# A change to a kernel

A Trainium2 kernel in Tile. Each change is traced through the code before it is run; then its result is given, and at the end why.

## The inputs

From the reference program:

~~~python
D_MODEL = 1024
BATCH = 1
SEQ = 512
DEPTH = 2
CHUNK = 128
N_MIXERS = 2
N_SGU_LAYERS = (DEPTH + 1) // 2
N_RET_LAYERS = DEPTH // 2
EPS = 1e-6
SGU_WIDTH = D_MODEL
SGU_GROUPS = 8
SGU_GROUP_DIM = SGU_WIDTH // SGU_GROUPS
RET_HEADS = 4
RET_QK_DIM = D_MODEL // RET_HEADS
RET_V_DIM = 2 * D_MODEL // RET_HEADS
RET_QK_WIDTH = RET_HEADS * RET_QK_DIM
RET_V_WIDTH = RET_HEADS * RET_V_DIM
RET_IN_WIDTH = 2 * RET_QK_WIDTH + 2 * RET_V_WIDTH
ROPE_BASE = 10000.0
FFN_HIDDEN = -(-8 * D_MODEL // (3 * 256)) * 256
kernel_name = "hybrid_sgu_retention_trunk"
_drawn_inputs = setup_inputs
def setup_inputs(seed: int = 0) -> dict:
    key = jax.random.key(seed)
    ks = jax.random.split(key, 16)
    f32 = jnp.float32
    def nrm(k, shape, scale):
        return jax.random.normal(k, shape, f32) * scale
    na, nb = N_SGU_LAYERS, N_RET_LAYERS
    x = jax.random.normal(ks[0], (BATCH, SEQ, D_MODEL), f32)
    positions = jnp.broadcast_to(jnp.arange(SEQ, dtype=jnp.int32), (BATCH, SEQ))
    return {
        "x": x,
        "positions": positions,
        "mix_norm_g": 1.0 + nrm(ks[1], (DEPTH, D_MODEL), 0.02),
        "ffn_norm_g": 1.0 + nrm(ks[2], (DEPTH, D_MODEL), 0.02),
        "final_norm_g": 1.0 + nrm(ks[3], (D_MODEL,), 0.02),
        "sgu_w_in": nrm(ks[4], (na, D_MODEL, 2 * SGU_WIDTH), D_MODEL ** -0.5),
        "sgu_w_s": nrm(ks[5], (na, SGU_GROUPS, CHUNK, CHUNK), CHUNK ** -0.5),
        "sgu_b_s": 1.0 + nrm(ks[6], (na, SGU_GROUPS, CHUNK), 0.02),
        "sgu_ln_g": 1.0 + nrm(ks[7], (na, SGU_WIDTH), 0.02),
        "sgu_ln_b": nrm(ks[8], (na, SGU_WIDTH), 0.02),
        "sgu_w_out": nrm(ks[9], (na, SGU_WIDTH, D_MODEL), SGU_WIDTH ** -0.5),
        "ret_w_in": nrm(ks[10], (nb, D_MODEL, RET_IN_WIDTH), D_MODEL ** -0.5),
        "ret_gn_g": 1.0 + nrm(ks[11], (nb, RET_V_WIDTH), 0.02),
        "ret_w_out": nrm(ks[12], (nb, RET_V_WIDTH, D_MODEL), RET_V_WIDTH ** -0.5),
        "ffn_w_gu": nrm(ks[13], (DEPTH, D_MODEL, 2 * FFN_HIDDEN), D_MODEL ** -0.5),
        "ffn_w_down": nrm(ks[14], (DEPTH, FFN_HIDDEN, D_MODEL), FFN_HIDDEN ** -0.5),
    }
def setup_inputs(seed=0):
    import zlib
    import numpy as np
    out = dict(_drawn_inputs(seed))
    spreads = {}
    factors = {'ffn_norm_g': 2.939,
     'final_norm_g': 3.003,
     'sgu_b_s': 3.881,
     'sgu_ln_g': 5.808,
     'sgu_ln_b': 6.458,
     'ret_gn_g': 7.015}
    for name, (base, spread) in spreads.items():
        noise = np.random.default_rng([zlib.crc32(name.encode()), seed]).standard_normal(out[name].shape)
        drawn = base * np.exp(spread * noise) if base else spread * noise
        out[name] = __import__('jax').numpy.asarray(drawn.astype(out[name].dtype))
    for name, factor in factors.items():
        out[name] = (out[name] * factor).astype(out[name].dtype)
    return out
~~~

## The kernel

This version passes the check below. Parts that the changes do not touch are left out, as marked.

~~~python
from contextlib import ExitStack
import concourse.bass as bass
import concourse.tile as tile
from concourse import mybir
from concourse.masks import make_identity
from concourse._compat import with_exitstack
F32 = mybir.dt.float32
F32R = mybir.dt.float32r
I32 = mybir.dt.int32
AF = mybir.ActivationFunctionType
ALU = mybir.AluOpType
PSUM = bass.MemoryType.PSUM
P = 128
T = 512
D = 1024
NC = T // P
KD = D // P
FF = 2816
KF = FF // P
HEADS = 4
GROUPS = 8
WAKE = 5
PREP = 5
FETCH = 8
ADD = 8
STEP = 3
LOAD = 3
HIGH = 6
SUM = 7
N_GEN = 38
N_TMP = 5
L6 = 0
L4 = 0
EPS = 1e-6
INV2PI = 0.15915494309189535
TWOPI = 6.283185307179586
def inv2pi_parts():
    parts, rest, bit = [], INV2PI_EXACT, 14
    for _ in range(5):
        whole = rest >> (EXACT_BITS - bit)
        parts.append(float(whole) * 2.0 ** -bit)
        rest -= whole << (EXACT_BITS - bit)
        bit += 12
    return parts
EXACT_BITS = 96
INV2PI_EXACT = 0x28BE60DB9391054A7F09D5F4
class Job:
    def __init__(self, run, steps=(), work=True):
        self.run, self.steps, self.work = run, list(steps), work
class Chain:
    going = []
    def __init__(self, *steps):
        self.steps = list(steps)
        self.step()
        Chain.going.append(self)
    def step(self):
        if self.steps:
            self.steps.pop(0)()
    def finish(self):
        while self.steps:
            self.step()
    @staticmethod
    def all_step():
        going, Chain.going = Chain.going, []
        for c in going:
            c.step()
        Chain.going = [c for c in going + Chain.going if c.steps]
def pipeline(jobs):
    weighted = [j for j in jobs if j.steps]
    leads = sorted({n for j in weighted for n, _ in j.steps})
    at = dict.fromkeys(leads, 0)
    done = 0
    for job in jobs:
        for n in leads if done else leads[::-1]:
            while at[n] < min(len(weighted), done + n):
                for m, step in weighted[at[n]].steps:
                    if m == n:
                        step()
                at[n] += 1
        if job.steps:
            done += 1
        if job.work:
            Chain.all_step()
        job.run()
@with_exitstack
def trunk(ctx, tc, x, positions, mix_g, ffn_g, fin_g, sgu_w_in, sgu_w_s, sgu_b_s, sgu_ln_g, sgu_ln_b,
          sgu_w_out, ret_w_in, ret_gn_g, ret_w_out, ffn_w_gu, ffn_w_down, invf, decay, out):
    nc = tc.nc
    const = ctx.enter_context(tc.tile_pool(name="const", bufs=1))
    xpool = ctx.enter_context(tc.tile_pool(name="xpool", bufs=1))
    gen = ctx.enter_context(tc.tile_pool(name="gen", bufs=N_GEN))
    xp = ctx.enter_context(tc.tile_pool(name="xp", bufs=2))
    tmp = ctx.enter_context(tc.tile_pool(name="tmp", bufs=N_TMP))
    small = ctx.enter_context(tc.tile_pool(name="small", bufs=2))
    psp = ctx.enter_context(tc.tile_pool(name="psp", bufs=1, space=PSUM))
    W2 = 2 * T
    H = T // 2
    def G(name, dtype=F32, shape=(P, 2, T)):
        return gen.tile(list(shape), dtype, tag="g", name=name)
    def XT(name, shape=(P, KD, T)):
        return xp.tile(list(shape), F32R, tag="x", name=name)
    def TMP(name):
        return tmp.tile([P, T], F32, tag="t", name=name)
    ps_free = [0, 1, 2, 3]
    ps_held = []
    def PS(name, shape=(P, 2, T)):
        s = ps_free.pop(0)
        t = psp.tile(list(shape), F32, tag=f"ps{s}", name=name)
        ps_held.append((t, s))
        return t
    def done(*tiles):
        for t in tiles:
            i = next(i for i, (u, _) in enumerate(ps_held) if u is t)
            ps_free.append(ps_held.pop(i)[1])
    def f32(t):
        return t.bitcast(F32)
    jobs = []
    def then(fn, work=False):
        jobs.append(Job(fn, work=work))
    late = []
    def late_one():
        if late:
            late.pop(0)()
    ident = const.tile([P, P], F32, name="ident")
    make_identity(nc, ident)
    ones = const.tile([P, P], F32, name="ones")
    nc.gpsimd.memset(ones, 1.0)
    eps = const.tile([P, 1], F32, name="eps")
    nc.gpsimd.memset(eps, EPS)
    onesr = const.tile([P, P], F32R, name="onesr")
    nc.vector.tensor_copy(onesr, ones)
    nc.scalar.activation(const.tile([P, 1], F32, name="first"), ones[:, 0:1], AF.Gelu_apprx_tanh)
    wake = PS("wake")
    for _ in range(WAKE):
        nc.tensor.matmul(wake[:, 0, 0:P], ones, ones, start=True, stop=True)
    done(wake)
    rows_in = {}
    def load_rows(queue, name, *srcs):
        n = sum(w.shape[0] * w.shape[1] for w in srcs) // P
        rows_in[name] = const.tile([n, P], F32, name=f"{name}_rows")
        r = 0
        for w in srcs:
            k = w.shape[0] * w.shape[1] // P
            queue.dma_start(rows_in[name][r:r + k], w.rearrange("l (m p) -> (l m) p", p=P))
            r += k
    def rows_to_cols(name):
        n = rows_in[name].shape[0]
        ps = PS(f"{name}_ps")
        nc.tensor.transpose(ps[:, 0, 0:n], rows_in[name], ident[0:n, 0:n])
        cols = const.tile([P, n], F32, name=f"{name}_cols")
        nc.vector.tensor_copy(cols, ps[:, 0, 0:n])
        done(ps)
        return lambda m: cols[:, m:m + 1]
    def fetch_tile(name, w, k0, nk, slices):
        wr = G(f"wr_{name}")
        c = 0
        for c0, n in slices:
            src = w[k0 * P:(k0 + nk) * P, c0:c0 + n].rearrange("(a p) n -> p a n", p=P)
            nc.sync.dma_start(wr[:, 0:nk, c:c + n], src)
            c += n
        return wr
    def halves(src, name, nk=2, cols=None):
        wh, wl = G(f"wh_{name}", F32R), G(f"wl_{name}", F32R)
        h, l, s = wh[:, 0:nk, :], wl[:, 0:nk, :], src[:, 0:nk, :]
        def high():
            if cols is None:
                nc.scalar.activation(h, s, AF.Copy)
            else:
                for a in range(nk):
                    nc.scalar.activation(h[:, a, :], s[:, a, :], AF.Copy, scale=cols[a])
        def low():
            if cols is None:
                nc.vector.tensor_tensor(l, s, f32(h), ALU.subtract)
            else:
                for a in range(nk):
                    nc.vector.scalar_tensor_tensor(l[:, a, :], s[:, a, :], cols[a], f32(h[:, a, :]), ALU.mult, ALU.subtract)
        return (wh, wl), high, low
    class Weights:
        def __init__(self, name, w, k0, slices, col_of=None):
            self.name, self.w, self.k0, self.slices = name, w, k0, slices
            self.cols = None if col_of is None else [col_of(k0 + a) for a in range(2)]
        def fetch(self):
            self.raw = fetch_tile(self.name, self.w, self.k0, 2, self.slices)
        def high(self):
            (self.h, self.l), high, self.low = halves(self.raw, self.name, 2, self.cols)
            high()
        def job(self, run):
            return Job(run, [(FETCH, self.fetch), (HIGH, self.high), (PREP, lambda: self.low())])
    def three(o, ah, al, bh, bl, start, stop):
        nc.tensor.matmul(o, ah, bh, start=start, stop=False, skip_group_check=True)
        nc.tensor.matmul(o, ah, bl, start=False, stop=False, skip_group_check=True)
        nc.tensor.matmul(o, al, bh, start=False, stop=stop, skip_group_check=True)
    xn = {}
    X = xpool.tile([P, NC, D], F32, name="X")
    def project_t(name, w, slices, evac, col_of=None, halves=False, mid=None):
        ws = [Weights(f"{name}_{kp}", w, 2 * kp, slices, col_of) for kp in range(KD // 2)]
        ps = []
        def run(kp, t0, t1):
            if not ps:
                ps.extend(PS(f"ps_{name}_{i}") for i in range(2))
            for m in range(4):
                o = ps[m // 2][:, m % 2, t0:t1]
                for a in range(2):
                    k = 2 * kp + a
                    sl = slice(m * P, (m + 1) * P)
                    first = k == 0 and (t1 == T)
                    three(o, ws[kp].h[:, a, sl], ws[kp].l[:, a, sl], xn["h"][:, k, t0:t1], xn["l"][:, k, t0:t1],
                          first, k == KD - 1)
        for kp in range(KD // 2):
            if halves:
                jobs.append(ws[kp].job(lambda kp=kp: run(kp, H, T)))
                if kp in (0, 2):
                    then(late_one)
            else:
                jobs.append(ws[kp].job(lambda kp=kp: run(kp, 0, T)))
            if mid and kp in mid:
                then(mid[kp])
        rest = []
        if halves:
            for kp in range(KD // 2):
                rest.append(Job(lambda kp=kp: run(kp, 0, H)))
                if mid and ("h", kp) in mid:
                    rest.append(Job(mid["h", kp], work=False))
        rest.append(Job(lambda: (evac(ps), done(*ps)), work=False))
        if not halves:
            jobs.extend(rest)
        return rest
    def project_n(name, w, slices, evac, col_of=None):
        ws = [Weights(f"{name}_{kp}", w, 2 * kp, slices, col_of) for kp in range(KD // 2)]
        ps = []
        def run(kp):
            if not ps:
                ps.extend(PS(f"ps_{name}_{i}") for i in range(2))
            for c in range(NC):
                natural_step(ps[c // 2][:, c % 2, :], c, kp, (ws[kp].h, ws[kp].l))
        for kp in range(KD // 2):
            jobs.append(ws[kp].job(lambda kp=kp: run(kp)))
        then(lambda: (evac(ps), done(*ps)))
    def natural_step(o, c, kp, w):
        wh, wl = w
        for a in range(2):
            k = 2 * kp + a
            sl = slice(c * P, (c + 1) * P)
            three(o, xn["h"][:, k, sl], xn["l"][:, k, sl], wh[:, a, :], wl[:, a, :], k == 0, k == KD - 1)
    ORDER = ("P1", "P7", "P6", "Q4", "P5", "P2", "P3")
    LATER = ("P1", "P7", "P6", "P2", "P5", "Q4", "P3")
    BLOCKS = {"P1": ("11",), "P7": ("22", "12"), "P6": ("22", "12", "11"), "Q4": ("22", "12", "11", "21"),
              "P5": ("12", "11"), "P2": ("21",), "P3": ("22",)}
    FROM = {"P6": "P7", "Q4": "P6"}
    def seven(name, w, groups, c1, c2, A, evac, mid=None, look=3, turned=False, order=ORDER, dma=(), onto=(),
              between=()):
        later = {"P6": L6, "Q4": L4} if "P6" in onto else {}
        steps = [(g, s, min(2, len(up) - s)) for g, (up, low) in enumerate(groups) for s in range(0, len(up), 2)]
        chain = {"P1": "X", "P7": "Y", "P6": "X", "Q4": "Y", "P5": "X", "P2": "Z", "P3": "X"}
        asks = [(p, g) for p in order for g in range(len(groups))]
        raw = {}
        parts = {}
        acc = {}
        def source(b, g, s, nk):
            k0 = groups[g][int(b[0]) - 1][s]
            c0 = (c1, c2)[int(b[1]) - 1]
            return w[k0 * P:(k0 + nk) * P, c0:c0 + T].rearrange("(a p) n -> p a n", p=P)
        def load(p, b, g, s, nk):
            raw[p, b, g, s] = G(f"wr_{name}_{p}{b}_{g}_{s}")
            nc.sync.dma_start(raw[p, b, g, s][:, 0:nk, :], source(b, g, s, nk))
        def add(p, b, g, s, nk):
            nc.gpsimd.dma_start(raw[p, 0, g, s][:, 0:nk, :], source(b, g, s, nk), accum_op=ALU.add)
        def fetch(p, g, s, nk):
            bs = BLOCKS[p]
            def first():
                load(p, bs[0], g, s, nk)
                raw[p, 0, g, s] = raw[p, bs[0], g, s]
            def second(b):
                return lambda: load(p, b, g, s, nk)
            if p in dma:
                n = len(bs) - 1
                return [(ADD + STEP * (n - 1) + LOAD, first)] + [
                    (ADD + STEP * (n - 1 - i), lambda b=b: add(p, b, g, s, nk)) for i, b in enumerate(bs[1:])]
            if p in FROM:
                return [(FETCH, second("21"))] if p == "Q4" and p not in onto else []
            if p == "P5":
                return [(FETCH, first)]
            return [(FETCH, first)] + [(FETCH, second(b)) for b in bs[1:]]
        def prepare(p, g, s, nk):
            lows = {}
            def plus(a, b):
                a, b = raw[a][:, 0:nk, :], raw[b][:, 0:nk, :]
                nc.vector.tensor_tensor(a, a, b, ALU.add)
            def total():
                if p in FROM:
                    raw[p, 0, g, s] = raw[FROM[p], 0, g, s]
                if p == "P7":
                    plus((p, 0, g, s), (p, "12", g, s))
                elif p == "P5":
                    plus((p, 0, g, s), ("P1", "11", g, s))
                elif p == "P6" and p not in onto:
                    plus((p, 0, g, s), ("P1", "11", g, s))
                elif p == "Q4" and p not in onto:
                    plus((p, 0, g, s), (p, "21", g, s))
            def high():
                parts[p, g, s], high_, lows[0] = halves(raw[p, 0, g, s], f"{name}_{p}_{g}_{s}", nk)
                high_()
            def low():
                lows[0]()
                for q in onto:
                    if FROM[q] == p:
                        add(p, BLOCKS[q][-1], g, s, nk)
            return ([] if p in dma else [(SUM, total)]) + [(HIGH, high), (PREP, low)]
        opens = ("P1", "P7", "P2")
        closes = ("Q4", "P2", "P3")
        chain = {"P1": "X", "P7": "Y", "P6": "X", "Q4": "Y", "P5": "X", "P2": "Z", "P3": "X"}
        def matmuls(p, g, s, nk, c):
            o = acc[chain[p]]
            ah, al = A(p, g)
            wh, wl = parts[p, g, s]
            cs = slice(c * P, (c + 1) * P)
            first = p in opens and (g, s) == steps[0][0:2]
            last = p in closes and (g, s, nk) == steps[-1]
            if not turned:
                for a in range(nk):
                    three(o[:, c, :], ah[:, s + a, cs], al[:, s + a, cs], wh[:, a, :], wl[:, a, :],
                          first and a == 0, last and a == nk - 1)
                return
            for m in (2 * c, 2 * c + 1):
                ms = slice(m * P, (m + 1) * P)
                for a in range(nk):
                    three(o[:, m, :], wh[:, a, ms], wl[:, a, ms], ah[:, s + a, :], al[:, s + a, :],
                          first and a == 0 and m == 2 * c, last and a == nk - 1)
        def run(i):
            p, (g, s, nk) = order[i // len(steps)], steps[i % len(steps)]
            if p in opens and i % len(steps) == 0:
                acc[chain[p]] = PS(f"{chain[p]}_{name}", (P, 4, H) if turned else (P, 2, T))
            if s == 0:
                j = asks.index((p, g))
                for q in asks[j:j + look]:
                    A(*q, ask=True)
            n = i % len(steps)
            if p != order[-1]:
                for c in range(2):
                    matmuls(p, g, s, nk, c)
                if n == len(steps) - 1:
                    evac(p, acc, None)
                    if p in closes:
                        done(acc[chain[p]])
            elif n < len(steps) - 2:
                for c in range(2):
                    matmuls(p, g, s, nk, c)
            elif n == len(steps) - 1:
                for c in range(2):
                    for st_ in steps[-2:]:
                        matmuls(p, *st_, c)
                    evac(p, acc, c)
                done(acc["X"])
            if mid and (p, n) in mid:
                mid[p, n]()
        for i in range(len(order) * len(steps)):
            p, st_ = order[i // len(steps)], steps[i % len(steps)]
            jobs.append(Job(lambda i=i: run(i), [(n - later.get(p, 0), step) for n, step in fetch(p, *st_) + prepare(p, *st_)]))
            if p == order[0] and i % len(steps) == len(steps) - 1:
                jobs.extend(between)
    def rows(k0, n):
        return [(list(range(k0, k0 + n // 2)), list(range(k0 + n // 2, k0 + n)))]
    def combos(name, quarter, sizes):
        made = {}
        sums = {}
        def new(n, g, dtype=F32):
            return G(f"{name}_{n}_{g}", dtype, (P, 4, H))[:, 0:sizes[g], :]
        def summed(n, g, a, b, op, dst=None):
            sums[n, g] = new(n, g) if dst is None else sums[dst, g]
            nc.vector.tensor_tensor(sums[n, g], a, b, op)
        def A(p, g, ask=False):
            if (p, g) not in made:
                sign = -1.0 if p in ("P5", "P3") else 1.0
                h, l = new(f"{p}h", g, F32R), new(f"{p}l", g, F32R)
                def src():
                    if p in ("P1", "Q4", "P2"):
                        return quarter(g, *{"P1": (0, 0), "Q4": (1, 1), "P2": (0, 1)}[p])
                    return sums[{"P7": "S3", "P6": "S2", "P5": "S1", "P3": "S2"}[p], g]
                def total():
                    if p == "P7":
                        summed("S3", g, quarter(g, 0, 0), quarter(g, 1, 0), ALU.subtract)
                    elif p == "P6":
                        summed("S1", g, quarter(g, 1, 0), quarter(g, 1, 1), ALU.subtract)
                        summed("S2", g, sums["S1", g], quarter(g, 0, 0), ALU.subtract)
                    elif p == "P3":
                        summed("S4", g, sums["S2", g], quarter(g, 0, 1), ALU.add, "S2")
                def high():
                    nc.scalar.activation(h, src(), AF.Copy, scale=sign)
                def low():
                    if sign == 1.0:
                        nc.vector.tensor_tensor(l, src(), f32(h), ALU.subtract)
                    else:
                        nc.vector.scalar_tensor_tensor(l, src(), sign, f32(h), ALU.mult, ALU.subtract)
                made[p, g] = Chain(*([total] if p in ("P7", "P6", "P3") else []), high, low), (h, l)
            chain, hl = made[p, g]
            if not ask:
                chain.finish()
            return hl
        return A
    def into_x(name, w, groups, A, ready=None, mid=None, look=3, halves=(0, 1)):
        norm = chunk_norm(name, ready) if ready else None
        def plus(i, j, ps, op, cs=(0, 1)):
            c0 = 2 * halves[i]
            q = X[:, c0 + cs[0]:c0 + cs[-1] + 1, j * T:(j + 1) * T]
            nc.vector.tensor_tensor(q, q, ps[:, cs[0]:cs[-1] + 1, :], op)
        def evac(p, acc, c):
            if p == "P1":
                t, q = G(f"s1_{name}"), X[:, 2 * halves[0]:2 * halves[0] + 2, 0:T]
                Chain(lambda: nc.scalar.activation(t, acc["X"], AF.Copy), lambda: nc.vector.tensor_tensor(q, q, t, ALU.add))
            elif p == "P7":
                plus(1, 1, acc["Y"], ALU.subtract)
            elif p == "P6":
                plus(1, 0, acc["X"], ALU.add)
            elif p == "Q4":
                plus(1, 0, acc["Y"], ALU.add)
                if norm:
                    norm(3, 0)
                    norm(2, 0)
            elif p == "P5" and norm:
                for k in (1, 0):
                    plus(1, 1, acc["X"], ALU.subtract, (k,))
                    norm(2 + k, 1)
            elif p == "P5":
                plus(1, 1, acc["X"], ALU.subtract)
            elif p == "P2":
                plus(0, 0, acc["Z"], ALU.add)
                if norm:
                    norm(0, 0)
                    norm(1, 0)
            elif norm:
                plus(0, 1, acc["X"], ALU.subtract, (c,))
                norm(c, 1)
            elif c == 1:
                plus(0, 1, acc["X"], ALU.subtract)
        mid = dict(mid or {})
        n = sum((len(up) + 1) // 2 for up, low in groups)
        if norm:
            for at in (("P2", n - 2), ("P2", n - 1)):
                mid[at] = late_one
        if n > 2:
            seven(name, w, groups, 0, T, A, evac, mid, look, dma=("P7",), onto=("P6", "Q4"))
        else:
            seven(name, w, groups, 0, T, A, evac, mid, look, order=LATER, dma=("P7", "P5"), onto=("Q4",))
    def last_rows(name, w, raws, ready, mid=None):
        where = [(r, a) for r, (get, ks) in enumerate(raws) for a in range(len(ks))]
        tiles = [k for get, ks in raws for k in ks]
        kt = len(where)
        hl = {}
        ps = {}
        def left(r, i):
            if (r, i) not in hl:
                get, ks = raws[r]
                h, l = (G(f"{name}_{q}{r}_{i}", F32R, (P, 4, H))[:, 0:len(ks), :] for q in "hl")
                src = get(i)[:, 0:len(ks), :]
                nc.scalar.activation(h, src, AF.Copy)
                nc.vector.tensor_tensor(l, src, f32(h), ALU.subtract)
                hl[r, i] = h, l
            return hl[r, i]
        ws = {(kp, j): Weights(f"{name}_{kp}_{j}", w, tiles[2 * kp], ((j * T, T),), None)
              for kp in range(kt // 2) for j in range(2)}
        def step(kp, j, c):
            if c not in ps:
                ps[c] = PS(f"ps_{name}_{c}")
            for a in range(2):
                k = 2 * kp + a
                r, i = where[k]
                h, l = left(r, c // 2)
                cs = slice((c % 2) * P, (c % 2 + 1) * P)
                wt = ws[kp, j]
                three(ps[c][:, j, :], h[:, i, cs], l[:, i, cs], wt.h[:, a, :], wt.l[:, a, :], k == 0, k == kt - 1)
        n_all = kt // 2 - 2
        for kp in range(n_all):
            for j in range(2):
                t = ws[kp, j]
                jobs.append(t.job(lambda kp=kp, j=j: [step(kp, j, c) for c in (3, 2, 1, 0)]))
                if mid and (kp, j) in mid:
                    then(mid[kp, j])
        norm = chunk_norm(name, ready)
        def chunk(c, kps, js):
            for j in js:
                for kp in kps:
                    step(kp, j, c)
        def add(c, j=None):
            if j is None:
                nc.vector.tensor_tensor(X[:, c, :], X[:, c, :], ps[c].rearrange("p j n -> p (j n)"), ALU.add)
            else:
                xj = X[:, c, j * T:(j + 1) * T]
                nc.vector.tensor_tensor(xj, xj, ps[c][:, j, :], ALU.add)
            if c > 0 or j == 1:
                done(ps[c])
            norm(c, j)
        def start(kp, j):
            left(where[2 * kp][0], 1)
            step(kp, j, 3)
            left(where[2 * kp][0], 0)
        ends = list(range(n_all, kt // 2))
        for j in range(2):
            for kp in ends:
                t = ws[kp, j]
                jobs.append(t.job(lambda kp=kp, j=j: start(kp, j)))
        then(lambda: add(3))
        for c in (2, 1, 0):
            then(lambda c=c: chunk(c, ends, (0,)), True)
            if c == 0:
                then(lambda: add(0, 0))
            if c < 2:
                then(late_one)
            then(lambda c=c: chunk(c, ends, (1,)), True)
            then(lambda c=c: add(c, 1 if c == 0 else None))
    def rsqrt_cols(src, n, scale, name):
        def new(q, bufs=2):
            return small.tile([P, n], F32, tag=f"{q}{n}", name=f"{q}_{name}", bufs=bufs)
        a = new("ra")
        nc.vector.tensor_scalar(a, src, scale, EPS, ALU.mult, ALU.add)
        i = small.tile([P, n], I32, tag=f"ri{n}", name=f"ri_{name}", bufs=2)
        nc.vector.tensor_scalar(i, a.bitcast(I32), 1, None, ALU.logical_shift_right)
        y = new("ry", 4)
        nc.vector.tensor_scalar(y.bitcast(I32), i, -1.0, float(0x5F3759DF), ALU.mult, ALU.add)
        for s in range(3):
            t, u, z = new("rt"), new("ru"), new("ry", 4)
            nc.vector.tensor_tensor(t, y, y, ALU.mult)
            nc.vector.scalar_tensor_tensor(u, t, -0.5, a, ALU.mult, ALU.mult)
            nc.vector.scalar_tensor_tensor(z, u, 1.5, y, ALU.add, ALU.mult)
            y = z
        return y
    def rows_of(cols, dst, name):
        ch = small.tile([P, NC], F32R, tag="ch", name=f"ch_{name}")
        nc.vector.tensor_copy(ch, cols)
        cl = small.tile([P, NC], F32R, tag="cl", name=f"cl_{name}")
        nc.vector.tensor_tensor(cl, cols, f32(ch), ALU.subtract)
        ps = PS(f"rp_{name}")
        for i, part in enumerate((ch, cl)):
            dg = tmp.tile([P, NC, P], F32R, tag="t", name=f"dg{i}_{name}")
            nc.vector.tensor_tensor(
                dg, ident[:, None, :].to_broadcast([P, NC, P]), f32(part)[:, :, None].to_broadcast([P, NC, P]), ALU.mult)
            nc.tensor.matmul(ps[:, 0, :], onesr, dg.rearrange("p c t -> p (c t)"), start=(i == 0), stop=(i == 1))
        nc.vector.tensor_copy(dst, ps[:, 0, :])
        done(ps)
    def gain_tile(name, g):
        t = G(name, F32, (P, D))
        nc.sync.dma_start(t, g.to_broadcast([P, D]))
        return t
    def chunk_norm(name, ready):
        ss = small.tile([P, NC], F32, tag="ss", name=f"ss_{name}")
        part = small.tile([P, 2 * NC], F32, tag="ss0", name=f"ss0_{name}")
        def norm(c, j=None):
            if j is None:
                sq = G(f"sq_{name}_{c}", F32, (P, D))
                nc.scalar.activation(sq, X[:, c, :], AF.Square, accum_out=ss[:, c:c + 1])
            else:
                sq = TMP(f"sq_{name}_{c}_{j}")
                both = part[:, 2 * c:2 * c + 2]
                nc.scalar.activation(sq, X[:, c, j * T:(j + 1) * T], AF.Square, accum_out=both[:, j:j + 1])
                if j == 0:
                    return
                nc.vector.tensor_tensor(ss[:, c:c + 1], both[:, 0:1], both[:, 1:2], ALU.add)
            ready(c, norm_factor(ss[:, c:c + 1], D, f"{name}_{c}"))
        return norm
    def norm_factor(ss, n, name):
        k = ss.shape[1]
        a, root, r, t, u, z = (small.tile([P, k], F32, tag=f"nf{k}{i}", name=f"nf{i}_{name}", bufs=4) for i in range(6))
        nc.scalar.activation(root, ss, AF.Sqrt, scale=1.0 / n, bias=eps)
        nc.vector.tensor_scalar(a, ss, 1.0 / n, EPS, ALU.mult, ALU.add)
        nc.vector.reciprocal(r, root)
        nc.vector.tensor_tensor(t, r, a, ALU.mult)
        nc.vector.tensor_tensor(t, t, r, ALU.mult)
        nc.vector.tensor_scalar(u, t, -0.5, 1.5, ALU.mult, ALU.add)
        nc.vector.tensor_tensor(z, u, r, ALU.mult)
        return z
    def turn(c, src, name):
        ps = PS(f"xT_{name}_{c}", (P, KD, P))
        for k in range(KD):
            nc.tensor.transpose(ps[:, k, :], src[:, k * P:(k + 1) * P], ident)
        if xn.get("name") != name:
            xn.update(name=name, h=XT(f"XH_{name}"), l=XT(f"XL_{name}"))
        cs = slice(c * P, (c + 1) * P)
        nc.scalar.activation(xn["h"][:, :, cs], ps, AF.Copy)
        nc.vector.tensor_tensor(xn["l"][:, :, cs], ps, f32(xn["h"][:, :, cs]), ALU.subtract)
        return ps
    def normed(name, g, more=None):
        gt = []
        def ready(c, r):
            if not gt:
                gt.append(gain_tile(f"g_{name}", g))
            xs = G(f"xs_{name}_{c}", F32, (P, D))
            nc.vector.scalar_tensor_tensor(xs, X[:, c, :], r, gt[0], ALU.mult, ALU.mult)
            def turn_late():
                with tc.high_priority():
                    ps = turn(c, xs, name)
                    if more is not None:
                        more(c, ps)
                done(ps)
            late.append(turn_late)
        return ready
    XR = {}
    def raw_copy(name):
        def copy(c, ps):
            if (name, c // 2) not in XR:
                XR[name, c // 2] = [G(f"xr_{name}_{c // 2}_{j}", F32, (P, 4, H)) for j in range(2)]
            cs = slice((c % 2) * P, (c % 2 + 1) * P)
            for j in range(2):
                nc.scalar.activation(XR[name, c // 2][j][:, :, cs], ps[:, 4 * j:4 * j + 4, :], AF.Copy)
        return copy
    def xA(name):
        made = {}
        def qr(i, j):
            return XR[name, 1 - i][j]
        s1 = []
        def A(p, g=0, ask=False):
            if p in ("P1", "P2", "Q4"):
                i, j = {"P1": (1, 0), "P2": (1, 1), "Q4": (0, 1)}[p]
                return tuple(xn[q][:, 4 * j:4 * j + 4, i * H:(i + 1) * H] for q in "hl")
            if p not in made:
                sign = -1.0 if p in ("P5", "P3") else 1.0
                h, l = (G(f"x{p}{q}_{name}", F32R, (P, 4, H)) for q in "hl")
                if p == "P6":
                    A("P5")
                elif p == "P3":
                    A("P6")
                s = G(f"x{p}_{name}", F32, (P, 4, H)) if p in ("P7", "P5") else s1[0]
                if p == "P5":
                    s1.append(s)
                def total():
                    a, b, op = {"P7": (qr(0, 0), qr(1, 0), ALU.subtract), "P5": (qr(1, 0), qr(1, 1), ALU.subtract),
                                "P6": (s, qr(0, 0), ALU.subtract), "P3": (s, qr(0, 1), ALU.add)}[p]
                    nc.vector.tensor_tensor(s, a, b, op)
                def high():
                    nc.scalar.activation(h, s, AF.Copy, scale=sign)
                def low():
                    nc.vector.scalar_tensor_tensor(l, s, sign, f32(h), ALU.mult, ALU.subtract)
                made[p] = Chain(total, high, low), (h, l)
            chain, hl = made[p]
            if not ask:
                chain.finish()
            return hl
        return A
    fin = []
    def finish(c, r):
        if not fin:
            fin.append(gain_tile("g_fin", fin_g[None, :]))
        for j in range(2):
            js = slice(j * T, (j + 1) * T)
            o = TMP(f"o{c}_{j}")
            nc.vector.scalar_tensor_tensor(o, X[:, c, js], r, fin[0][:, js], ALU.mult, ALU.mult)
            nc.sync.dma_start(out[c * P:(c + 1) * P, js], o)
    ss2 = small.tile([P, NC], F32, tag="ss2", name="ss2", bufs=1)
    w_in = sgu_w_in[0]
    def load_x(c):
        for j in range(2):
            nc.sync.dma_start(X[:, c, j * T:(j + 1) * T], x[c * P:(c + 1) * P, j * T:(j + 1) * T])
    def square_in(c):
        sq = G(f"xq{c}", F32, (P, D))
        if c == 0:
            nc.vector.scalar_tensor_tensor(sq, X[:, c, :], 1.0, X[:, c, :], ALU.mult, ALU.mult, accum_out=ss2[:, c:c + 1])
        else:
            nc.scalar.activation(sq, X[:, c, :], AF.Square, accum_out=ss2[:, c:c + 1])
# ... lines 657 to 675 left out
        for kp in range(i + 1):
# ... lines 677 to 682 left out
    st = [small.tile([P, 2, nc.vector.BN_STATS_DIM], F32, tag=f"bn{c}", name=f"bn{c}", bufs=1) for c in range(NC)]
    def activate_v(j, ps):
        for i in range(2):
            v[i][j] = G(f"v{i}_{j}")
            for a in range(2):
                c = 2 * i + a
                nc.scalar.activation(v[i][j][:, a, :], ps[i][:, a, :], AF.Gelu_apprx_tanh, scale=rc[:, c:c + 1])
                nc.vector.bn_stats(st[c][:, j, :], v[i][j][:, a, :])
    then(lambda: (activate_v(0, vps), done(*vps)))
    cos_t = [None]
    sin_t = [None]
    CS = const.tile([P, 2, T], F32, name="CS")
    def rotary_tables():
        pos = tmp.tile([P, T], I32, tag="t", name="pos")
        nc.sync.dma_start(pos, positions.to_broadcast([P, T]))
        inv = const.tile([P, 1], F32, name="inv")
# ... lines 699 to 710 left out
        def frac(t, o):
            n_terms[0] += 1
            n = tmp.tile([P, T], I32, tag="t", name=f"turn{n_terms[0]}")
            nc.vector.tensor_copy(n, t)
            nc.vector.tensor_tensor(o, t, n, ALU.subtract)
            return o
        def times(t, part, plus=None):
            n_terms[0] += 1
            o = TMP(f"turns{n_terms[0]}")
            if plus is None:
                nc.vector.tensor_scalar(o, t, part, None, ALU.mult)
            else:
                nc.vector.scalar_tensor_tensor(o, t, part, plus, ALU.mult, ALU.add)
            return o
# ... lines 725 to 744 left out
    def gn_col(m):
        return gain_col(m)
    def lng_col(g):
        return gain_col(16 + g)
    def lnb_col(g):
        return gain_col(24 + g)
# ... lines 751 to 755 left out
    R = G("R0")[:, 0, :]
    def prepare_mix():
        ps = PS("wsT", (P, GROUPS, P))
        for g in range(GROUPS):
            nc.tensor.transpose(ps[:, g, :], wsn[:, g, :], ident)
        nc.vector.tensor_copy(wst, ps)
        done(ps)
        nc.gpsimd.affine_select(
            out=wst, in_=wst, compare_op=ALU.is_ge, fill=0.0, base=0,
            pattern=[[0, GROUPS], [1, P]], channel_multiplier=-1)
    def prepare_bias():
        ps = PS("rowsum", (P, GROUPS, P))
        for j in range(2):
            nc.tensor.matmul(ps[:, 4 * j:4 * j + 4, :], ones, wst[:, 4 * j:4 * j + 4, :], start=True, stop=True)
        for g in range(GROUPS):
            nc.vector.scalar_tensor_tensor(add_b[:, g, :], ps[:, g, :], lnb_col(g), add_b[:, g, :], ALU.mult, ALU.add)
        done(ps)
    def normalize_v():
        mv = small.tile([P, NC, 2], F32, tag="mv", name="mv", bufs=1)
        for c in range(NC):
            nc.vector.bn_aggr(mv[:, c, :], st[c].rearrange("p j s -> p (j s)"))
        rs = rsqrt_cols(mv[:, :, 1], NC, 1.0, "ln")
        for j in range(2):
            for c in range(NC):
                vc = v[c // 2][j][:, c % 2, :]
                nc.vector.tensor_scalar(vc, vc, mv[:, c, 0:1], rs[:, c:c + 1], ALU.subtract, ALU.mult)
    def after_v1(ps):
        rows_of(rc, R, "n0")
        activate_v(1, ps)
        normalize_v()
        prepare_mix()
    rotary = rotary_tables()
    def turn_tables():
        next(rotary, None)
# ... lines 790 to 792 left out
    def gate_u(j, ps):
        yq[j] = [G(f"y{j}_{i}", F32, (P, 4, H)) for i in range(2)]
        for i in range(4):
            g = 4 * j + i
            t = TMP(f"ur{g}")
            nc.vector.tensor_tensor(t, ps[i // 2][:, i % 2, :], R, ALU.mult)
            u = TMP(f"u{g}")
            nc.scalar.activation(u, t, AF.Gelu_apprx_tanh)
            for h in range(2):
                hs = slice(h * H, (h + 1) * H)
                nc.vector.tensor_tensor(yq[j][h][:, i, :], u[:, hs], mx[g // 2][:, g % 2, hs], ALU.mult)
# ... lines 804 to 823 left out
    def feed_forward(l, ready):
# ... lines 825 to 829 left out
        def hidden(u, i):
            gates[u].finish()
            return hq[u][i]
        xparts = xA(f"f{l}")
        def first_evac(ps):
            sl = G(f"silu{l}_l")
            nc.scalar.activation(sl, ps[0], AF.Silu)
            e = G(f"hf{l}")
            nc.vector.tensor_tensor(e, sl, ps[1], ALU.mult)
            first.append(e)
        def gather():
            he.extend([[G(f"he{l}_{a}_{i}", F32, (P, 4, H)) for i in range(2)] for a in range(2)])
            for a in range(2):
                for i in range(2):
                    nc.scalar.activation(he[a][i][:, 2, :], first[0][:, a, i * H:(i + 1) * H], AF.Copy)
        def unit(u, mid=None, between=()):
            st_ = {}
            def copy(key, src):
                st_[key] = G(f"{key}_{l}_{u}", F32, (P, 4, H))
                nc.scalar.activation(st_[key], src, AF.Copy)
            def product(i, r, g, parts):
                for ms, part in parts:
                    dst = he[part][i][:, 0:2, :] if u == 4 else hq[u][i][:, ms, :]
                    nc.vector.scalar_tensor_tensor(dst, r[:, ms, :], -1.0, g[:, ms, :], ALU.mult, ALU.mult)
            def evac(p, acc, c):
# ... lines 855 to 871 left out
                elif p == "P3":
                    product(1, acc["X"], st_["s1"], [(slice(2 * c, 2 * c + 2), c)])
            seven(f"gu{l}_{u}", w, rows(0, KD), u * T, FF + u * T, xparts, evac, mid, turned=True, order=LATER, dma=("P7",), onto=("Q4",),
                  between=between)
        t = [list(range(4 * u, 4 * u + 4)) for u in range(5)]
        A = [combos(f"h{l}_0", lambda g, i, j: hidden(j, 1 - i), (4,)),
             combos(f"h{l}_1", lambda g, i, j: he[j][i][:, 0:3, :] if g else hidden(2 + j, i), (4, 3))]
        rest = project_t(f"gl{l}", w, ((20 * P, 2 * P), (FF + 20 * P, 2 * P)), first_evac, halves=True,
                  mid={("h", 0): lambda: xparts("P5", ask=True), ("h", 1): lambda: xparts("P7", ask=True), ("h", 2): lambda: xparts("P6", ask=True),
                       ("h", 3): lambda: xparts("P3", ask=True)})
        unit(0, between=rest)
        unit(1, {("P2", 1): lambda: A[0]("P1", 0, ask=True), ("P5", 0): lambda: A[0]("P7", 0, ask=True), ("P3", 1): lambda: A[0]("P6", 0, ask=True)})
        into_x(f"dn{l}_0", ffn_w_down[l], [(t[0], t[1])], A[0], halves=(1, 0))
        unit(2, {**{(p, 0): turn_tables for p in LATER}, ("P3", 1): turn_tables} if l == 0 else None)
        unit(3)
        unit(4, {("P2", 1): lambda: A[1]("P1", 0, ask=True), ("P5", 0): lambda: A[1]("P7", 0, ask=True), ("P3", 1): lambda: A[1]("P6", 0, ask=True)})
        into_x(f"dn{l}_1", ffn_w_down[l], [(t[2], t[3]), ([16, 17, 20], [18, 19, 21])], A[1], ready, look=5)
    feed_forward(0, normed("r", mix_g[1:2], raw_copy("r")))
    xparts = xA("r")
    rw = ret_w_in[0]
    zq = [[None, None] for _ in range(HEADS)]
    def rotate(ps, name):
        cb = CS[:, 0:1, :].to_broadcast([P, 2, T])
        sb = CS[:, 1:2, :].to_broadcast([P, 2, T])
        tc_, ts_ = G(f"tc_{name}"), G(f"ts_{name}")
        nc.vector.tensor_tensor(tc_, ps, cb, ALU.mult)
        nc.vector.tensor_tensor(ts_, ps, sb, ALU.mult)
        def rest():
            nc.vector.tensor_tensor(tc_[:, 0, :], tc_[:, 0, :], ts_[:, 1, :], ALU.subtract)
            nc.vector.tensor_tensor(tc_[:, 1, :], tc_[:, 1, :], ts_[:, 0, :], ALU.add)
        h, l = G(f"{name}h", F32R), G(f"{name}l", F32R)
        return (h, l), (rest, lambda: nc.scalar.activation(h, tc_, AF.Copy),
                        lambda: nc.vector.tensor_tensor(l, tc_, f32(h), ALU.subtract))
    OFF = (0, 512, 0, 896)
    def head(hd):
        st_ = {}
        ready = []
        def after_qk(ps):
            dec = TMP(f"dec{hd}")
            nc.sync.dma_start(dec, decay[hd])
            q, k = rotate(ps[0], f"q{hd}"), rotate(ps[1], f"k{hd}")
            st_["qk"] = [dec, q, k]
        def rotated(i):
            hl, steps = st_["qk"][1 + i]
            st_["qk"][1 + i] = hl, Chain(*steps)
        def ready_to_score():
            st_["s"] = [(G(f"{n}{hd}", F32R, (P, W2)), const.tile([P, H], F32R, tag=n, name=f"{n}2_{hd}")) for n in ("sh", "sl")]
# ... lines 919 to 965 left out
        def values():
# ... lines 967 to 969 left out
            ss = small.tile([P, NC], F32, tag="oss", name=f"oss{hd}")
# ... lines 971 to 987 left out
        def turn_z():
            for i in (1, 0):
                zq[hd][i] = G(f"z{hd}_{i}", F32, (P, 4, H))
                ps = PS(f"zT{hd}_{i}", (P, 4, H))
                for m in range(4):
                    for a in range(2):
                        nc.tensor.transpose(ps[:, m, a * P:(a + 1) * P], st_["g", i][:, a, m * P:(m + 1) * P], ident)
                for m in range(4):
                    nc.scalar.activation(zq[hd][i][:, m, :], ps[:, m, :], AF.Copy, scale=gn_col(4 * hd + m))
                done(ps)
        def first(mid):
            return project_t(f"qk{hd}", rw, ((hd * 256, 256), (D + hd * 256, 256)), after_qk, halves=(hd == 0), mid=mid)
        def second(mid=None, between=()):
            seven(f"vg{hd}", rw, rows(0, KD), 2 * D + hd * T, 4 * D + hd * T, xparts, evac,
                  {("P7", 0) if hd == 0 else ("P1", 1): lambda: rotated(0), ("P7", 1): lambda: rotated(1),
                   ("P2", 1): lambda: (ready_to_score(), scores(0), scores(1)),
                   ("P5", 1): lambda: (scores(2), scores(3)), **(mid or {})}, order=LATER, dma=("P7", "P5"), onto=("Q4",),
                  between=between)
            if hd < 3:
                then(values)
        return first, second, turn_z, values
    outA = combos("z", lambda g, i, j: zq[2 * g + j][i], (4, 4))
# ... lines 1010 to 1021 left out
    feed_forward(1, finish)
    pipeline(jobs)
_INS = ["x", "positions", "mix_norm_g", "ffn_norm_g", "final_norm_g", "sgu_w_in", "sgu_w_s", "sgu_b_s", "sgu_ln_g",
        "sgu_ln_b", "sgu_w_out", "ret_w_in", "ret_gn_g", "ret_w_out", "ffn_w_gu", "ffn_w_down"]
def _constants():
    import numpy as np
    half = 128
    invf = (1.0 / (10000.0 ** (np.arange(half) / half))).astype(np.float32).reshape(half, 1)
    log_gamma = np.log1p(-(2.0 ** (-5.0 - np.arange(HEADS)))).astype(np.float32).astype(np.float64)
    diff = (np.arange(T)[None, :] - np.arange(P)[:, None]).astype(np.float64)
    table = np.where(diff >= 0, np.exp(log_gamma[:, None, None] * np.maximum(diff, 0.0)), 0.0) / 16.0
    return {"invf": invf, "decay": table.astype(np.float32)}
def kernel(**inputs):
# ... lines 1035 to 1042 left out
    args = [nc.dram_tensor(n, a.shape, mybir.dt.from_np(a.dtype), kind="ExternalInput").ap() for n, a in arrays.items()]
    args.append(nc.dram_tensor("out_0", (T, D), F32, kind="ExternalOutput").ap())
# ... lines 1045 to 1049 left out
~~~

## The check

Each version is built for the chip and then run in the instruction-level simulator with its race detector on. The run must end, and the outputs must be finite and agree with the reference within bounds. A version can fail by a data race, a semaphore race, a deadlock, NaN or inf, wrong values, a read of memory that it has not written, or a refusal by the build. The simulator fills memory that was never written with NaN and refuses most reads of bytes that still belong to an earlier tile. Tile gives a tile its slot at its first write; tiles of one tag take their slots in the order in which the code first writes them, while other ready work may be reordered; a deadlock over slots is found when the kernel is built. The race detector takes semaphore waits and drains, with what follows from them, as order. Queue order serves between TensorE's matmuls and transposes, except in the row-tile case below; on another engine it does not order a compute instruction's write after an earlier compute instruction's read, whatever the distance. It also counts as data races, when nothing orders them, two engines on one PSUM bank and 32-partition quadrant, reads included; two matmuls from different row tiles of one tiling mode into one bank and quadrant; and two Pool instructions in which different Q7 cores both read or both write the same 16 partitions, the cores being counted from each operand's start partition. A wait on an engine's compute instruction covers its earlier compute instructions. Most reads of SBUF or PSUM bytes last written under another tensor's name are refused, padding included.

## Change 1, to the kernel above

~~~diff
--- before.py
+++ after.py
@@ -31,6 +31,7 @@
 N_TMP = 5
 L6 = 0
 L4 = 0
+KP0 = 0
 EPS = 1e-6
 INV2PI = 0.15915494309189535
 TWOPI = 6.283185307179586
@@ -209,7 +210,7 @@
         for kp in range(KD // 2):
             if halves:
                 jobs.append(ws[kp].job(lambda kp=kp: run(kp, H, T)))
-                if kp in (0, 2):
+                if kp == KP0:
                     then(late_one)
             else:
                 jobs.append(ws[kp].job(lambda kp=kp: run(kp, 0, T)))
@@ -332,7 +333,7 @@
                 acc[chain[p]] = PS(f"{chain[p]}_{name}", (P, 4, H) if turned else (P, 2, T))
             if s == 0:
                 j = asks.index((p, g))
-                for q in asks[j:j + look]:
+                for q in asks[j:j + (1 if between and i == 0 else look)]:
                     A(*q, ask=True)
             n = i % len(steps)
             if p != order[-1]:
@@ -356,8 +357,11 @@
         for i in range(len(order) * len(steps)):
             p, st_ = order[i // len(steps)], steps[i % len(steps)]
             jobs.append(Job(lambda i=i: run(i), [(n - later.get(p, 0), step) for n, step in fetch(p, *st_) + prepare(p, *st_)]))
-            if p == order[0] and i % len(steps) == len(steps) - 1:
-                jobs.extend(between)
+            if between and p == order[0]:
+                if i == 0:
+                    then(late_one)
+                if i == len(steps) - 1:
+                    jobs.extend(between)
     def rows(k0, n):
         return [(list(range(k0, k0 + n // 2)), list(range(k0 + n // 2, k0 + n)))]
     def combos(name, quarter, sizes):
~~~

### Trace

1. The hunks:
 - `KP0 = 0` is a new constant.
 - `project_t`: `late_one` follows only kp 0 instead of kp 0 and 2. It touches when a `turn` writes `xn` (pool `xp`), an `XR` tile (tag `g`) and a PSUM slot.
 - `seven.run`: at `i == 0` with a non-empty `between`, one ask is made instead of `look`. It touches tag `g` tiles of `xA`.
 - `seven` job list: with `between`, a `late_one` follows job 0. `jobs.extend(between)` stays after the last step of the first product.

2. Which turns are in `late`? With ORDER in `into_x`, `norm(2 + k, 1)` for k in (1, 0) queues chunks 3, 2; P2 steps n-2 and n-1 pop them. P3 queues 0, then 1. In `last_rows`, `ready` comes as 3, 2, 1, 0, and pops after the first halves of c=1 and c=0 take 3 and 2. Two turns remain either way, for columns 0..255. Now one pops after kp 0, the other after P1 job 0.

3. Is a half-transposed `xn` read too soon? `run(kp, H, T)` reads columns 256..511, from turns 3 and 2. `rows(0, KD)` gives up = 0..3 and low = 4..7, so steps are s=0 and s=2. P1 in `xA` is (i, j) = (1, 0): `xn[q][:, 0:4, 256:512]`, again chunks 2 and 3. The job order is P1 step 0, `late_one`, P1 step 1, `rest`. `rest` runs `run(kp, 0, H)`, after both turns have written. Closed by that order.

4. Would an ask reach `XR` before the last turn? P7's `total` reads `qr(0, 0)` and `qr(1, 0)`, hence `XR[name, 1]` and `XR[name, 0]`; the latter's columns 128..255 come from chunk 1, or 0..127 if chunk 0 is last. The old look of 3 at i=0 would have read them too early, giving unwritten bytes. The new slice `asks[0:1]` is P1 alone, which makes no chain. In `feed_forward` the next asks are `("h", 0)` P5, then P7, P6, P3, all after the turn. Where no mid asks, P7 at i=2 asks with look 3, also after it.

5. Does the new chain order spoil `s1`? P5 is now made first and appends S1. P7 has its own `s`. P6 calls `A("P5")` without ask, so P5's high and low finish before P6's `total` overwrites `s1[0]`; P3 likewise finishes P6. The values are the same.

6. PSUM: at the moved turn, `project_t` holds two slots and `acc["X"]` one. `ps_free.pop(0)` takes the fourth, and `done(ps)` returns it before P7 opens Y. Each slot is `[P,2,T]` or equal size, 4 KiB, two banks under its own tag, so no bank is shared. No pop from an empty list.

7. Could the longer life of `xs` of the last chunk exhaust the 38 slots? Count tag `g` after P1 step 0, weighted jobs done = 5 in a feed-forward. Indices 5..9 hold h and l: 10. Index 10 holds raw and h: 2. Indices 11 and 12 hold raws: 2. P1 raws kept: 2. P7 raws: 2. The four `ws` pairs still needed by `rest`: 8. `XR`: 4. `xs`: 1. Total 31. Formerly the asks for P7, P5 and P6 put 3+3+2 = 8 tiles here against this one `xs`, so this region falls. In `rest` the asks add 3, 3, 2, 2 while each finished kp frees 2, and `XR` drains; then two more for `sl` and `e`. Below 38.

8. Is the second turn always popped? `feed_forward` prints `unit(0, between=rest)`. For head 0 the call lies in left-out lines 1010 to 1021. The printed `second(mid, between=())` passes `between` on, and `("P7", 0) if hd == 0` for `rotated(0)` needs `after_qk` finished between P1 and P7, which fits `rest` placed there. Other calls have an empty `between`, keep `look`, and gain no job.

9. Engines: the turn is TensorE transposes to PSUM, then ScalarE and VectorE reads into SBUF. The Trainium skill's PSUM page warns that two engines on one bank and quadrant collide; Tile serializes same-bank pairs inside the tensor, including the two readers. No operand changes, and no semaphore is handwritten.

10. Weighing: the riskiest access is P7's read of `XR[name, 0]`, closed by the one-ask slice at i=0 and the `late_one` before `rest`. Slot demand drops in the region counted in step 7. The residual doubt is head 0's unseen call. The forecast is a pass.

Verdict before the run: it passes the check (chance of passing: 91 in 100).

### Result

The version passed the check.

## Why change 1 passed

A near version read memory that it had not written, or went out of bounds:

~~~text
RuntimeError: Attempt to read data for sbuf tensor xr_f0_0_0_1382 (id: 237) accessed memory that's potentially conflicting with
  - so_h1_1_1105 (line 100, id: 182)
~~~

From that version to this one:

~~~diff
--- before.py
+++ after.py
@@ -334,5 +334,5 @@
             if s == 0:
                 j = asks.index((p, g))
-                for q in asks[j:j + look]:
+                for q in asks[j:j + (1 if between and i == 0 else look)]:
                     A(*q, ask=True)
             n = i % len(steps)
~~~

The riskiest place is the last turn, now queued behind P1's first step. `if kp == KP0:` leaves one of the two remaining turns in `late`, and `if i == 0:` / `then(late_one)` pops it only after `run(0)` has traced its asks.

With `look` at 3, those asks are P1, P7 and P6. P1 returns slices of `xn`. P7 builds a `Chain`, whose constructor runs `total` at once, reading `qr(0, 0)` and `qr(1, 0)`. The second is `XR[name, 0][0]`, of which only one chunk's columns are written by then. That is the near version's message: `xr_f0_0_0_1382` is read where bytes still belong to `so_h1_1_1105`. The message names the tensor; that P7's `total` is the reader is likely, as the first such read in the code. The checker's refusal of bytes from an earlier tile decides the near version.

`(1 if between and i == 0 else look)` leaves only P1, which reads no `XR`. The second turn then precedes P1 step 1, `rest` with its P5, P7, P6 and P3 asks, and P7's own ask at i = 2.

The delayed columns of `xn` are safe too. `run(kp, H, T)` and P1 read columns 256..511, from chunks 2 and 3, and `run(kp, 0, H)` comes after both turns.

On a chip. No chip run of this version is shown, and a pass in the simulator leaves that open.

The trace in hindsight. The forecast was right. Step 4 decided it: the old look would read `XR[name, 0]` too early, and the one-ask slice prevents that. The near run confirms it for f0.

Step 7 has one false count: "put 3+3+2 = 8 tiles here". Right after `run(0)`, old P7 had written only its `s`, P5 all three, and P6's `total` reused `s1[0]`: 4 tiles. The count grows to 8 in later `Chain.all_step` calls. The new version has no more there: one `xs` and four `XR` tiles against these 4 and the one `XR` tile that P3 still reads.

Step 7 counts a feed-forward only, and head 0's slot demand was not added up. Step 8's "Other calls have an empty `between`" rests partly on left-out head calls. The pass shows only that neither did harm in this check.

To carry over. When a tile's last writer is moved later in the job list, check every look-ahead that builds a chain before it, because `Chain` runs its first step when it is made.
